# A change to a kernel

A Trainium2 kernel in raw Bass. Each change is traced through the code before it is run; then its result is given, and at the end why.

## The inputs

From the reference program:

~~~python
D_MODEL = 1024
BATCH = 1
SEQ = 512
DEPTH = 2
DEC_BATCH = 1
DEC_SEQ = 512
PAST_LEN = 128
N_MIXERS = 2
N_A_LAYERS = (DEPTH + 1) // 2
N_B_LAYERS = DEPTH // 2
HEAD_DIM = 64
DILATION_PAIRS = ((128, 1), (512, 4), (2048, 16))
N_GROUPS_A = len(DILATION_PAIRS)
HEADS_PER_GROUP = 4
N_HEADS_A = N_GROUPS_A * HEADS_PER_GROUP
ATTN_WIDTH = N_HEADS_A * HEAD_DIM
CHUNK = 128
GATE_WIDTH = D_MODEL
N_SPATIAL_GROUPS = 8
SPATIAL_GROUP_WIDTH = GATE_WIDTH // N_SPATIAL_GROUPS
D_FF = 2816
CONV_WIDTH = 3
EPS = 1e-6
NEG_INF = -1e30
kernel_name = 'hybrid_dilated_attn_chunk_gmlp_encoder'
_drawn_inputs = setup_inputs
def setup_inputs(seed: int = 0) -> dict:
    key = jax.random.key(seed)
    ks = jax.random.split(key, 18)
    f32 = jnp.float32
    def nrm(k, shape, scale):
        return jax.random.normal(k, shape, f32) * scale
    def gain(k, shape):
        return 1.0 + 0.02 * jax.random.normal(k, shape, f32)
    return {
        'x_prompt': nrm(ks[0], (BATCH, SEQ, D_MODEL), 1.0),
        'x_sample': nrm(ks[1], (DEC_BATCH, DEC_SEQ, D_MODEL), 1.0),
        'attn_norm_g': gain(ks[2], (N_A_LAYERS, D_MODEL)),
        'attn_w_qkv': nrm(ks[3], (N_A_LAYERS, D_MODEL, 3 * ATTN_WIDTH), D_MODEL ** -0.5),
        'attn_q_norm_g': gain(ks[4], (N_A_LAYERS, HEAD_DIM)),
        'attn_k_norm_g': gain(ks[5], (N_A_LAYERS, HEAD_DIM)),
        'attn_w_o': nrm(ks[6], (N_A_LAYERS, ATTN_WIDTH, D_MODEL), ATTN_WIDTH ** -0.5),
        'gmlp_norm_g': gain(ks[7], (N_B_LAYERS, D_MODEL)),
        'gmlp_w_in': nrm(ks[8], (N_B_LAYERS, D_MODEL, 2 * GATE_WIDTH), D_MODEL ** -0.5),
        'gmlp_v_norm_g': gain(ks[9], (N_B_LAYERS, GATE_WIDTH)),
        'gmlp_w_spatial': nrm(ks[10], (N_B_LAYERS, N_SPATIAL_GROUPS, CHUNK, CHUNK), CHUNK ** -0.5),
        'gmlp_b_spatial': gain(ks[11], (N_B_LAYERS, N_SPATIAL_GROUPS, CHUNK)),
        'gmlp_w_out': nrm(ks[12], (N_B_LAYERS, GATE_WIDTH, D_MODEL), GATE_WIDTH ** -0.5),
        'ffn_norm_g': gain(ks[13], (DEPTH, D_MODEL)),
        'ffn_w_up': nrm(ks[14], (DEPTH, D_MODEL, 2 * D_FF), D_MODEL ** -0.5),
        'ffn_conv_w': nrm(ks[15], (DEPTH, CONV_WIDTH, 2 * D_FF), CONV_WIDTH ** -0.5),
        'ffn_conv_b': nrm(ks[16], (DEPTH, 2 * D_FF), 0.02),
        'ffn_w_down': nrm(ks[17], (DEPTH, D_FF, D_MODEL), D_FF ** -0.5),
    }
def setup_inputs(seed=0):
    import zlib
    import numpy as np
    out = dict(_drawn_inputs(seed))
    spreads = {}
    factors = {'attn_norm_g': 8.0,
     'attn_q_norm_g': 8.0,
     'attn_k_norm_g': 8.0,
     'gmlp_norm_g': 3.43,
     'gmlp_v_norm_g': 24.827,
     'gmlp_b_spatial': 24.855,
     'ffn_conv_b': 11.968,
     'ffn_norm_g': 8.0}
    for name, (base, spread) in spreads.items():
        noise = np.random.default_rng([zlib.crc32(name.encode()), seed]).standard_normal(out[name].shape)
        drawn = base * np.exp(spread * noise) if base else spread * noise
        out[name] = __import__('jax').numpy.asarray(drawn.astype(out[name].dtype))
    for name, factor in factors.items():
        out[name] = (out[name] * factor).astype(out[name].dtype)
    return out
~~~

## The kernel

This version passes the check below. Parts that the changes do not touch are left out, as marked.

~~~python
from contextlib import ExitStack
import concourse.bass as bass
from concourse import mybir
F32 = mybir.dt.float32
F32R = mybir.dt.float32r
ACT = mybir.ActivationFunctionType
ALU = mybir.AluOpType
AX_X = mybir.AxisListType.X
ds = bass.ds
P = 128
D = 1024
S = 512
KD = D // P
NS = 2
HD = 64
AW = 768
KO = AW // P
R = 4
FF = 2816
FT = FF // P
NLAYER = 2
EPS = 1e-6
QK_TILES = 2 * KO
VH = AW // 2
GH = D // 2
NT = S // P
# ... lines 27 to 32 stand in the diff
DN_WO = DN_QKN + QK_TILES * NS
DN_ST2 = DN_WO + KD * NS
DN_WOUT = DN_ST2 + 4
WT_QK = 0
WT_WO = WT_QK + QK_TILES
WT_U = WT_WO + KD
# ... lines 39 to 47 left out
HALFK = 4
# ... lines 49 to 51 left out
POS = {jq: n for n, jq in enumerate(ORDER)}
# ... lines 53 to 57 left out
NPAIR = FT // 2
# ... lines 59 to 72 left out
STEP = {e: n for n, e in enumerate(STEPS)}
# ... lines 74 to 82 left out
FINAL = {ms: i for i, ms in enumerate(TARGET)}
# ... lines 84 to 105 left out
BANKS = 4
def build(nc, xT, w_qkv, w_o, w_in, w_out, w_up, w_down, wsT, bs, vec, dist, squares, yT):
    with ExitStack() as ctx:
# ... lines 109 to 123 left out
        eps, at = place("eps", [P, 2], F32, at)
# ... lines 125 to 131 left out
        sq_low, _ = place("sq_low", [P, S], F32R, at)
# ... lines 133 to 135 left out
        act1h, at = place("act1h", [P, KD, NS, S], F32R, at)
        act1l, at = place("act1l", [P, KD, NS, S], F32R, at)
# ... lines 138 to 141 left out
        KB = 1024
        actP = (act1h, act1l)
        actQ = (act2h, act2l)
        qk, at = place("qk", [P, QK_TILES, NS, S], F32, act2_at)
# ... lines 146 to 153 left out
        late_root, _ = place("late_root", [P, S], F32, at)
        sq_high, at = place("sq_high", [P, S], F32R, at)
        late_roots = (sq, late_root)
# ... lines 157 to 160 left out
        xsq, _ = place("xsq", [P, 4, NS, S], F32, act2_at + QK_TILES * NS * S * 4)
        v_diag, _ = place("v_diagonals", [P, NS, NT, P], F32, w_at + 8 * KB)
        dist_sb, _ = place("dist_sb", [P, 9, P], F32, dist_at)
        owh, at = place("owh", [P, 2, KO, P], F32R, w_at)
        owl, at = place("owl", [P, 2, KO, P], F32R, at)
        ows, at = place("ows", [P, 2, KO, P], F32, at)
        tail1 = act1_at + KO * NS * S * 4
        z_sb, _ = place("z", [P, 2, KEYS], F32, tail1)
        z2_sb = rstd[:].rearrange("p s n -> p (s n)")[:, 0:KEYS]
        z_first = [place(f"z_first{q}", [P, KEYS], F32, w_at + 8 * q * KB)[0] for q in range(2)]
        xsum, _ = place("xsum", [P, 2, S], F32, tail1)
        pT, _ = place("pT", [P, 2, KEYS], F32, tail1 + KD * NS * S * 4)
        ffn_mem = []
        for layer, u_at, d_at in ((0, act2_at, act1_at), (1, act1_at, act2_at)):
# ... lines 175 to 179 left out
            sums, _ = place("sums" + n, [P, 4, HALFK, P], F32, r_at + (16 if layer == 0 else 8) * KB)
# ... lines 181 to 184 left out
            yg, _ = place("gate_out" + n, [P, NS, S], F32, d_at + 48 * KB)
            hb, _ = place("hidden" + n, [P, NS, S], F32, d_at + 52 * KB)
            dg, _ = place("diagonals" + n, [P, NS, NT, P], F32, d_at + 40 * KB)
            q1, _ = place("hid_one" + n, [P, NPAIR, 2, S], F32, d_at)
            t4, _ = place("hid_four" + n, [P, NPAIR, 2, S], F32R, d_at)
# ... lines 190 to 198 left out
            sq2, _ = place("squares2" + n, [P, 2, S], F32, d_at + 44 * KB)
# ... lines 200 to 202 left out
        hidden = nc.dram_tensor("hidden_kept", (NLAYER, FT, P, NS, S), F32).ap()
# ... lines 204 to 218 left out
        gws, _ = place("gws", [P, 4, GH], F32, at)
        mws, at = place("mws", [P, 2, KD, P], F32, at)
        assert at <= nc.sbuf_usable_end
        bank = ctx.enter_context(nc.psum_tensor("bank", [P, 8, S], F32))
        bank_flat = bank[:].rearrange("p b n -> p (b n)")
        G_ATTN, G_GMLP, G_FFN, G_V, G_QK = 0, 8, 16, 32, 40
        CW, CB = 52, 52 + NLAYER * 3 * 2 * FT
# ... lines 226 to 239 left out
        dn_ev = sem("dn_ev")
# ... lines 241 to 304 left out
        qn_sqrt = sem("qn_sqrt")
        qn_rec = sem("qn_rec")
        qn_piece = sem("qn_piece")
        s_mm = sem("s_mm")
        z_seg = sem("z_seg")
# ... lines 310 to 317 left out
        o_hi = sem("o_hi")
        o_lo = sem("o_lo")
# ... lines 320 to 332 left out
        y_lo = sem("y_lo")
        stored = sem("stored")
        block = ctx.enter_context(nc.Block())
        def u_group(t):
            return UP_U + (4 * t - 2 if t else 0)
        def gate_group(t):
# ... lines 339 to 344 stand in the diff
            return z_sb[:, n % 3] if n % 3 < 2 else z2_sb
        def banks(j):
            z = j % 2
            return 5 * z, 5 * z + 1, 5 * z + 2, 3 + z
        def raw_landed(layer, j):
# ... lines 350 to 355 left out
        def _(sp):
# ... lines 357 to 368 left out
            def with_v_slab(sl):
# ... lines 370 to 374 left out
                if sl == 3:
                    for i, m in enumerate((ident, heads1, ones)):
# ... lines 377 to 380 left out
            def qk_load(t):
                for h in range(2):
                    to = (h if t % 3 == 0 else 1 - h) * HD
                    c = t * P + h * HD
                    sp.dma_start(qws[:, t % 2, :, to:to + HD], w_qk[:, :, c:c + HD]).then_inc(qk_ld[t % 2], 16)
            slabs(vws, w_qk, 2 * AW, VH, 0, (0, 1), with_v_slab)
            for t in range(2, QK_TILES):
                sp.wait_ge(wt_split, t - 1)
                qk_load(t)
            sp.wait_ge(wt_split, QK_TILES)
            sp.dma_start(dist_sb[:], dist).then_inc(dist_ld, 16)
            sp.wait_ge(up_mm, UP_U)
            for q in range(2):
                sp.dma_start(ows[:, q], w_o_v[:, :, q * P:(q + 1) * P]).then_inc(wt_ld[q], 16)
            with sp.Fori(0, KD // 2 - 1) as j:
                for q in range(2):
                    sp.wait_ge(wt_split, j * 2 + (WT_WO + q + 1))
                    sp.dma_start(ows[:, q], w_o_v[:, :, ds(j * (2 * P) + (2 + q) * P, P)]).then_inc(wt_ld[q], 16)
# ... lines 399 to 456 left out
            def ffn_loads(layer):
                raw_load(layer, 0)
                for m in range(KD):
                    if layer == 0:
                        sp.wait_ge(x_nat, 2 * m + 2)
                    else:
                        sp.wait_ge(dn_ev, BANKS + DN_WOUT + (4 if m < 2 else 2 * m + 2))
                    sp.dma_start(x_kept[layer, m], x[:, m].rearrange("p s n -> p (s n)")).then_inc(x_out, 16)
                    if m == 0 and layer == 0:
                        sp.wait_ge(pv_mm, NUNIT)
# ... lines 467 to 507 left out
            sp.wait_ge(z_seg, 2 * NUNIT)
# ... lines 509 to 532 left out
        def _(pe):
            mm = nc.tensor.matmul
            def passes(out, wh, wl, ah, al, first, last):
                mm(out, wh, ah, start=first, stop=False)
                mm(out, wh, al, start=False, stop=False)
                return mm(out, wl, ah, start=False, stop=last)
# ... lines 539 to 544 left out
            def stats(n, s, adds, cols):
                pe.wait_ge(sq_add, adds)
                pe.wait_ge(dn_ev, n + 1)
                mm(bank[:, 4 + n % 4], ones[:], sumsq[:, s], start=True, stop=True).then_inc(dn_mm, 1)
                if cols:
                    n += 1
                    pe.wait_ge(dn_ev, n + 1)
                    for c in range(NT):
                        last = mm(bank[:, 4 + n % 4, c:c + 1], sumsq[:, s, c * P:(c + 1) * P], ones[:, 0:1],
                                  start=True, stop=True)
                    last.then_inc(dn_mm, 1)
            def qk_group(n0, m0, r):
                q, s = r // 2, r % 2
                if s == 0:
                    pe.wait_ge(wt_split, m0 + (q + 1))
# ... lines 560 to 567 stand in the diff
                for h in range(2):
                    for k in range(KD):
                        sl = KD * h + k
                        pe.wait_ge(vs_split, sl + 1)
                        for b in range(NS * NT):
                            s, c = b // NT, b % NT
# ... lines 574 to 584 left out
                            xh, xl = act1h[:, k, s, c * P:(c + 1) * P], act1l[:, k, s, c * P:(c + 1) * P]
                            mm(o, xh, vwh[:, sl % 4], start=(k == 0), stop=False, skip_group_check=True)
                            mm(o, xh, vwl[:, sl % 4], start=False, stop=False, skip_group_check=True)
                            last = mm(o, xl, vwh[:, sl % 4], start=False, stop=(k == KD - 1),
                                      skip_group_check=True)
                            if k == KD - 1:
                                if h == 0:
                                    pe.wait_ge(v_dg, s + 1)
                                    last = mm(bank[:, b, VH:S], ones[:], v_diag[:, s, c], start=True, stop=True,
# ... lines 594 to 597 left out
                        if h == 0 and k == KD - 3:
                            pe.wait_ge(mat_ld, 16 * 3)
                            pe.wait_ge(sq_add, KD)
                            for b in range(NS * NT):
                                s, c = b // NT, b % NT
                                last = mm(bank[:, NS * NT - 1, VH + b:VH + b + 1], sumsq[:, s, c * P:(c + 1) * P],
                                          ones[:, 0:1], start=False, stop=True, skip_group_check=True)
                            last.then_inc(v_stat, 1)
            def gv_tokens(step):
                for p in range(NPASS):
                    s = p % 2
                    for k in range(KD):
                        sl = KD * p + k
                        pe.wait_ge(vs_split, NSLAB_V + sl + 1)
                        for c in range(NT):
# ... lines 613 to 615 left out
                            if k == 0:
# ... lines 617 to 622 left out
                                elif p == 1:
                                    pe.wait_ge(dn_ev, BANKS + DN_WOUT)
                            o = bank[:, b]
                            xh, xl = actQ[0][:, k, s, c * P:(c + 1) * P], actQ[1][:, k, s, c * P:(c + 1) * P]
                            mm(o, xh, gwh[:, sl % 4], start=(k == 0), stop=False)
                            mm(o, xh, gwl[:, sl % 4], start=False, stop=False)
                            last = mm(o, xl, gwh[:, sl % 4], start=False, stop=(k == KD - 1))
# ... lines 630 to 635 left out
            for b in range(BANKS):
                pe.wait_ge(up_ev, b + 1)
                pe.wait_ge(dn_ev, b + 1)
# ... lines 639 to 645 left out
                if r:
                    qk_norm(0, r - 1)
            with pe.Fori(1, QK_TILES // 2 - 1) as j:
                for r in range(4):
                    qk_group(j * 4, j * 2, r)
                    qk_norm(j * 4, r - 1)
# ... lines 652 to 658 stand in the diff
                    pe.wait_ge(up_ev, UP_U + 2)
# ... lines 660 to 676 stand in the diff
                pe.wait_ge(z_done, n + 1)
                if n == 0:
                    pe.wait_ge(up_ev, BANKS + UP_U)
                if n >= 1:
                    pe.wait_ge(t_ev, n)
                for b in range(KEYS // P):
                    last = nc.tensor.transpose(bank_flat[:, 2 * S + b * P:2 * S + (b + 1) * P],
                                               z_buf(n)[:, b * P:(b + 1) * P], ident[:])
# ... lines 685 to 707 stand in the diff
                far(1)
                near(1)
                far(2)
                near(2)
                near(3).then_inc(pv_mm, 1)
            def wo_group(j, r, ks=range(KO)):
                q, s, n = r // 2, r % 2, j * 4 + (DN_WO + r)
                if s == 0:
                    pe.wait_ge(wt_split, j * 2 + (WT_WO + q + 1))
                pe.wait_ge(dn_ev, n + 1)
                for k in ks:
                    last = passes(bank[:, 4 + (DN_WO + r) % 4], owh[:, q, k], owl[:, q, k],
                                  act1h[:, k, s], act1l[:, k, s], k == 0, k == KO - 1)
# ... lines 721 to 728 stand in the diff
                    qk_norm(0, QK_TILES * NS - 3)
                if n == 2:
                    qk_norm(0, QK_TILES * NS - 2)
                if 0 <= n - 2 < NUNIT:
                    turn(n - 2)
                if n == 3:
                    qk_norm(0, QK_TILES * NS - 1)
# ... lines 736 to 744 stand in the diff
            with pe.Fori(1, KD // 2) as j:
                for r in range(4):
                    wo_group(j, r)
            def triple(out, wh, wl, ah, al, first, last):
                mm(out, wh, ah, start=first, stop=False, skip_group_check=True)
                mm(out, wh, al, start=False, stop=False, skip_group_check=True)
                return mm(out, wl, ah, start=False, stop=last, skip_group_check=True)
            def norm_cols(layer, adds):
                pe.wait_ge(dn_ev, BANKS + (DN_WOUT if layer else DN_WO) + KD * NS)
                pe.wait_ge(sq_add, adds)
                for s in range(NS):
                    for c in range(NT):
                        last = mm(bank[:, 6, s * NT + c:s * NT + c + 1], sumsq[:, s, c * P:(c + 1) * P],
                                  ones[:, 0:1], start=True, stop=True)
                last.then_inc(st_col, 1)
            def norm_rows(layer):
                for s in range(NS):
                    pe.wait_ge(st_diag, layer * NS + s + 1)
                    mm(bank[:, 5 - s], ones[:], ffn_mem[layer]["dg"][:, s].rearrange("p c n -> p (c n)"),
                       start=True, stop=True).then_inc(st_row, 1)
            def plain_job(layer, j, act, xg0, adds):
                a, b, c, d = banks(j)
                for q in quarters(j):
                    n, half = POS[j, q], q % 2
                    pe.wait_ge(sp_lo, layer * NENT + n + 1)
                    if j == 0 and layer and q == 0:
                        pe.wait_ge(up_ev, BANKS + UP_U + 4 * KD)
# ... lines 772 to 850 left out
            pe.wait_ge(up_ev, BANKS + UP_U)
# ... lines 852 to 881 left out
            for r in range(KD * NS):
# ... lines 883 to 885 left out
                pe.wait_ge(dn_ev, n + 1)
# ... lines 887 to 912 left out
        def _(act):
# ... lines 914 to 916 left out
            def ring_hi(tile, stage, wh, used=None, q=None):
# ... lines 918 to 920 left out
                else:
                    act.wait_ge(wt_ld[q], ((tile - QK_TILES) // 2) * 16 + 16)
                if used is not None:
                    act.wait_ge(used[0], used[1])
                A(wh[:, q], stage[:, q], ACT.Copy).then_inc(wt_hi, 1)
            act.dma_start(v_sb[:], vec).then_inc(const_ld, 16)
            act.wait_ge(eps_set, 1)
            A(rstd_col[:, 0, 0:1], eps[:, 0:1], ACT.Copy).then_inc(table_ld, 1)
            act.wait_ge(const_ld, 16)
            def slab_hi(sl, stage, wh, n0):
                act.wait_ge(vs_ld[sl % 4], 16 * ((n0 + sl) // 4 + 1))
                slab_wait(act, sl, n0)
                A(wh[:, sl % 4], stage[:, sl % 4], ACT.Copy).then_inc(vs_hi, 1)
            def x_hi(k):
                if k == 0:
                    act.wait_ge(x_first_ld, 16)
                    A(act1h[:, 0, 0], x[:, 0, 0], ACT.Copy, scale=col(G_ATTN)).then_inc(x_first_hi, 1)
                    act.wait_ge(x_ld[0], 16)
                    A(act1h[:, 0, 1], x[:, 0, 1], ACT.Copy, scale=col(G_ATTN)).then_inc(xg_hi, 1)
                else:
                    act.wait_ge(x_ld[k], 16)
                    A(act1h[:, k], x[:, k], ACT.Copy, scale=col(G_ATTN + k)).then_inc(xg_hi, 1)
# ... lines 943 to 952 left out
            A(rstd_col[:].rearrange("p s c -> p (s c)"), bank[:, NS * NT - 1, VH:VH + NS * NT], ACT.Sqrt,
              scale=1.0 / D, bias=eps[:, 0:1]).then_inc(v_root, 1)
            def root(n, width):
                act.wait_ge(dn_mm, n + 1)
                b = bank[:, 4 + n % 4, 0:width]
                A(b, b, ACT.Sqrt, scale=1.0 / D, bias=eps[:, 0:1]).then_inc(st_sqrt, 1)
            def v_out(h, b):
# ... lines 960 to 963 left out
                A(vt[:, s, c, h * VH:(h + 1) * VH], bank[:, b, 0:VH], ACT.Copy, scale=rstd_col[:, s, c:c + 1]) \
                    .then_inc(v_ev, 1)
                if h == 0:
                    A(rstd[:, s, c * P:(c + 1) * P], bank[:, b, VH:S], ACT.Copy).then_inc(v_row, 1)
            def token_ev(p, dst, width, func):
                half, s = p // 2, p % 2
                for c in range(NT):
                    act.wait_ge(v_mm, NS * 2 * NT + p * NT + c + 1)
                    A(dst[:, s, c, half * width:(half + 1) * width], bank[:, 4 * s + c, 0:width], func,
                      scale=rstd_col[:, s, c:c + 1]).then_inc(v_ev, 1)
# ... lines 974 to 983 left out
            def qk_step(n0, r, split, sqrt):
                if sqrt:
                    qk_sqrt(n0 + (r - 1), (r - 1) % 4)
                act.wait_ge(up_ev, n0 + (BANKS + r + 1))
                A(sq[:], sumsq[:, r % 2], ACT.Square).then_inc(qn_raw, 1)
                act.wait_ge(qn_raw, n0 + (r + 1))
                A(sq_high[:], sq[:], ACT.Copy).then_inc(qn_high, 1)
                if split and r % 2 == 1:
# ... lines 992 to 994 left out
                    A(qwh[:, q], qws[:, q], ACT.Copy).then_inc(wt_hi, 1)
            def qk_sqrt(n, r):
                act.wait_ge(dn_mm, n + (DN_QKN + 1))
                b = bank[:, 4 + (DN_QKN + r) % 4]
                A(b, b, ACT.Sqrt, scale=1.0 / HD, bias=eps[:, 0:1]).then_inc(qn_sqrt, 1)
            act.wait_ge(mat_ld, 16 * 3)
            A(heads1_r[:], heads1[:], ACT.Copy).then_inc(heads_set, 1)
            for r in range(4):
                qk_step(0, r, True, r > 0)
            with act.Fori(1, QK_TILES // 2 - 1) as j:
                for r in range(4):
                    qk_step(j * 4, r, True, True)
            for r in range(2):
                qk_step(QK_TILES * NS - 4, r, False, True)
            def late_square(g):
                act.wait_ge(up_ev, BANKS + UP_U - 1 + g)
                A(sq[:], sumsq[:, g], ACT.Square).then_inc(qn_raw, 1)
                act.wait_ge(qn_raw, QK_TILES * NS - 1 + g)
                A(sq_high[:], sq[:], ACT.Copy).then_inc(qn_high, 1)
            for n in range(NUNIT + 3):
                u = n - 2
                if 0 <= u < NUNIT:
# ... lines 1017 to 1019 left out
                    A(pT[:, u % 2], bank_flat[:, 2 * S:2 * S + KEYS], ACT.Copy).then_inc(t_ev, 1)
                if n == 2:
                    act.wait_ge(dn_mm, QK_TILES * NS - 1)
                    late_square(1)
                if n < NUNIT:
                    act.wait_ge(z_seg, 2 * n + 2)
                    z = z_buf(n)
                    A(z, z, ACT.Exp, scale=-1.0, bias=smax[:, n % 3, 1:2],
                      accum_out=smax[:, n % 3, 2:3]).then_inc(z_exp, 1)
                if n == 0:
                    qk_sqrt(QK_TILES * NS - 3, 1)
                    late_square(0)
# ... lines 1032 to 1051 stand in the diff
                        r = 2 * q + s
                        resid_x(j * 4 + (DN_WO + r), j * 2 + q, s, actQ, G_FFN, j * 4 + (8 + r),
                                j * 4 + (SQ_1 + r), s)
                    if split:
                        act.wait_ge(wt_ld[q], j * 16 + 32)
                        act.wait_ge(dn_mm, j * 4 + (DN_WO + 2 * q + 2))
                        A(owh[:, q], ows[:, q], ACT.Copy).then_inc(wt_hi, 1)
            def resid_x(n, m, s, dst, gain, xg_n, sq_n, perm):
                added = value(n + (BANKS + 1))
                act.wait_ge(const_ld, 16)
                act.wait_ge(dn_ev, added)
                A(xv(m, s, True), xsum[:, perm].rearrange("p (r i) -> p r i", r=R), ACT.Copy).then_inc(x_nat, 1)
# ... lines 1064 to 1067 left out
            def xv(m, s, unperm=False):
                v = x[:, ds(m, 1), s].rearrange("p o n -> p (o n)")
                return v.rearrange("p (i r) -> p r i", r=R) if unperm else v
            def resid_hi(m, s, dst, gain):
                A(dst[0][:, ds(m, 1), s].rearrange("p o n -> p (o n)"), xv(m, s), ACT.Copy,
                  scale=col(m + gain)).then_inc(xg_hi, 1)
# ... lines 1074 to 1083 left out
            def ffn(layer):
# ... lines 1085 to 1087 left out
                def hi(n):
# ... lines 1089 to 1098 left out
                    elif n >= 2:
                        act.wait_ge(dn_mm, (DN_WOUT if layer else DN_WO) + KD * NS)
                    A(mem["spl"][n % RING][:, 0], src, ACT.Copy).then_inc(sp_hi, 1)
                def done(j, o):
                    act.wait_ge(prod, w0 + POS[j, o] + 1)
                def copy_t1(j):
# ... lines 1105 to 1107 left out
                    A(t1, bank[:, banks(j)[0]], ACT.Copy).then_inc(cp_t1, 1)
                def copy_u2(j):
                    done(j, P6)
                    act.wait_ge(c_add, adds_before(layer, j))
                    A(u2, bank[:, banks(j)[0]], ACT.Copy).then_inc(cp_u2, 1)
                def copy_p5(j):
# ... lines 1114 to 1116 left out
                    A(sumsq[:, j % 2], bank[:, banks(j)[2]], ACT.Copy).then_inc(cp_p5, 1)
                def mid(j, q):
# ... lines 1119 to 1130 left out
                    A(dst, bank[:, (b, d, c, a)[q]], ACT.Identity, scale=col(tap),
                      bias=col(CB + layer * 2 * FT + tile)).then_inc(cv_mid, 1)
# ... lines 1133 to 1135 left out
                def part(o, src):
                    A(bh[o][:], src, ACT.Copy).then_inc(b_hi, 1)
# ... lines 1138 to 1140 left out
                def first_jobs():
# ... lines 1142 to 1145 left out
                    A(rstd_col[:].rearrange("p s c -> p (s c)"), bank[:, 6, 0:NS * NT], ACT.Sqrt, scale=1.0 / D,
                      bias=eps[:, 0:1]).then_inc(st_root, 1)
                    act.wait_ge(x_out, 16 * KD * (layer + 1))
                    act.wait_ge(xg_lo, KD + 32 * layer + 16)
                    for k in range(HALFK):
                        A(x[:, k, 1], x[:, k, 1], ACT.Copy, scale=col(G_FFN + layer * KD + k)).then_inc(b_gain, 1)
                    hi(5)
                    for s in range(NS):
                        act.wait_ge(st_row, layer * NS + s + 1)
                        A(rstd[:, s], bank[:, 5 - s], ACT.Copy).then_inc(st_copy, 1)
                    for k in range(KD):
                        act.wait_ge(b_norm, layer * 12 + k + 1)
                        A(bh[(P1, P2)[k // HALFK]][:, k % HALFK], x[:, k, 0], ACT.Copy).then_inc(b_hi, 1)
# ... lines 1159 to 1235 left out
                def step_hi(n):
# ... lines 1237 to 1264 left out
                    A(wh, src, ACT.Copy).then_inc(d_hi, 1)
# ... lines 1266 to 1280 left out
                    A(hh, src, ACT.Copy).then_inc(d_hi, 1)
# ... lines 1282 to 1320 left out
            def v_norm(s):
# ... lines 1322 to 1329 left out
                A(vrs[:, s], vrs[:, s], ACT.Sqrt, scale=1.0 / D, bias=eps[:, 0:1]).then_inc(vv_sqrt, 1)
            for sl in range(4, NSLAB):
# ... lines 1332 to 1335 left out
                if p == 1 and k == 3:
                    act.wait_ge(dn_ev, BANKS + DN_WOUT)
                if p >= 1 and k == 3:
                    token_ev(p - 1, gv_sb, GH, ACT.Gelu_apprx_tanh)
                if sl in (24, 25):
                    q = sl % 2
                    act.wait_ge(wt_ld[q], 16 * ((WT_U - QK_TILES) // 2) + 16)
                    A(u_first[q][:, 0], u_first_ld[q][:], ACT.Copy).then_inc(wt_hi, 1)
# ... lines 1344 to 1350 left out
            for t in range(KD):
                for s in range(NS):
                    n = u_group(t) + s
                    act.wait_ge(up_ev, BANKS + n + 1)
# ... lines 1355 to 1357 left out
            for s in range(NS):
                for k in range(KD):
# ... lines 1360 to 1363 left out
                    A(act2h[:, k, s], u_sb[:, k, s], ACT.Copy).then_inc(y_hi, 1)
            act.wait_ge(y_lo, KD * NS)
            before, first_jobs, up_job, down = ffn(1)
            for r in range(KD * NS):
# ... lines 1368 to 1370 left out
                act.wait_ge(dn_ev, BANKS + DN_WOUT + r + 1)
# ... lines 1372 to 1376 left out
        def _(dve):
# ... lines 1378 to 1380 left out
            def lo(out, whole, high):
                return V.tensor_tensor(out, whole, f(high), ALU.subtract)
            def ring_lo(tile, stage, wh, wl):
                q = tile % 2
                dve.wait_ge(wt_hi, tile + 1)
                lo(wl[:, q], stage[:, q], wh[:, q]).then_inc(wt_split, 1)
            for i in range(BANKS):
                V.memset(smax[:, 0, i:i + 1], 0.0).then_inc(up_ev, 1)
            for i in range(BANKS):
                V.memset(smax[:, 1, i:i + 1], 0.0).then_inc(dn_ev, 1)
            V.memset(eps[:], EPS).then_inc(eps_set, 1)
# ... lines 1392 to 1395 left out
            def slab_lo(sl, stage, wh, wl, n0):
                dve.wait_ge(vs_hi, n0 + sl + 1)
                lo(wl[:, sl % 4], stage[:, sl % 4], wh[:, sl % 4]).then_inc(vs_split, 1)
# ... lines 1399 to 1405 left out
            def x_lo(k):
                if k == 0:
                    dve.wait_ge(x_first_hi, 1)
                    xg(act1l[:, 0, 0], x[:, 0, 0], col(G_ATTN), act1h[:, 0, 0]).then_inc(x_first_lo, 1)
                    dve.wait_ge(xg_hi, 1)
                    xg(act1l[:, 0, 1], x[:, 0, 1], col(G_ATTN), act1h[:, 0, 1]).then_inc(xg_lo, 1)
                else:
                    dve.wait_ge(xg_hi, k + 1)
                    xg(act1l[:, k], x[:, k], col(G_ATTN + k), act1h[:, k]).then_inc(xg_lo, 1)
            for k, sl in V_ORDER:
# ... lines 1416 to 1419 left out
                if k == KD - 1:
                    for m in range(KO):
                        tile, far = m % 3 + KO * (m // 3), m % 3 > 0
                        for h in range(2):
                            rows, j = slice(h * HD, (h + 1) * HD), 2 * (m // 3) + (1 - h if far else h)
                            gain = v_sb[rows, G_QK + tile:G_QK + tile + 1]
                            V.tensor_scalar(gain, gain, -(HD ** -0.5) / SLOPES[j], None, ALU.mult) \
# ... lines 1427 to 1430 left out
                elif sl == KD - 2:
                    input_square(KD - 1)
            def inverse(n, out, nst):
                dve.wait_ge(st_sqrt, nst + 1)
                width = out.shape[-1]
                V.reciprocal(out, bank[:, 4 + n % 4, 0:width]).then_inc(dn_ev, 1)
# ... lines 1437 to 1443 left out
            for sl in range(KD, NSLAB_V):
                slab_lo(sl, vws, vwh, vwl, 0)
                if sl == KD + 5:
                    for q in range(2):
                        ring_lo(q, qws, qwh, qwl)
            def qk_norm(n, r, m):
                s = r % 2
                dve.wait_ge(qn_sqrt, n + 1)
                b = bank[:, 4 + (DN_QKN + r) % 4]
                V.reciprocal(b, b).then_inc(qn_rec, 1)
                dve.wait_ge(qn_rec, n + 1)
                V.scalar_tensor_tensor(out=qk[:, ds(m, 1), s].rearrange("p o n -> p (o n)"), in0=sumsq[:, s],
                                       scalar=col(m + G_QK), in1=b, op0=ALU.mult, op1=ALU.mult) \
                    .then_inc(dn_ev, 1)
            def qk_step(n0, m0, r, split, norm):
                dve.wait_ge(up_mm, n0 + (r + 1))
                s = r % 2
                if not (isinstance(n0, int) and n0 + r < 2):
                    dve.wait_ge(dn_ev, n0 + (BANKS + DN_QKN + r - 1))
# ... lines 1463 to 1465 left out
                if split and r % 2 == 1:
                    q = r // 2
                    dve.wait_ge(wt_hi, m0 + (q + 3))
                    lo(qwl[:, q], qws[:, q], qwh[:, q]).then_inc(wt_split, 1)
            dve.wait_ge(v_row, NS * NT)
            dve.wait_ge(q_scaled, KO * 2)
            for r in range(4):
                qk_step(0, 0, r, True, r > 0)
            with dve.Fori(1, QK_TILES // 2 - 1) as j:
                for r in range(4):
                    qk_step(j * 4, j * 2, r, True, True)
            for r in range(2):
                qk_step(QK_TILES * NS - 4, QK_TILES - 2, r, False, True)
# ... lines 1479 to 1482 left out
            dve.wait_ge(dist_scaled, 2)
            def norm(n):
                z = z_buf(n)
                dve.wait_ge(z_exp, n + 1)
                V.reciprocal(smax[:, n % 3, 3:4], smax[:, n % 3, 2:3]).then_inc(z_rec, 1)
# ... lines 1488 to 1494 stand in the diff
                if n == 3:
                    dve.wait_ge(up_mm, UP_U)
# ... lines 1497 to 1521 stand in the diff
                    r = QK_TILES * NS - 2 + n
                    dve.wait_ge(up_mm, r + 1)
                    dve.wait_ge(dn_ev, BANKS + DN_QKN + r - 1)
                    V.tensor_tensor(sumsq[:, n], bank[:, 2 + n], rstd[:, n], ALU.mult).then_inc(up_ev, 1)
                if n in LATE:
                    g, i = LATE[n]
                    width = S // PIECES[g]
                    piece = slice(i * width, (i + 1) * width)
                    dve.wait_ge(qn_sqrt, QK_TILES * NS - 1 + g)
                    V.reciprocal(late_roots[g][:, piece], late_roots[g][:, piece]).then_inc(qn_piece, 1)
                    if i == PIECES[g] - 1:
                        dve.wait_ge(qn_piece, sum(PIECES[:g + 1]))
                        V.scalar_tensor_tensor(out=qk[:, QK_TILES - 1, g], in0=sumsq[:, g],
# ... lines 1535 to 1547 stand in the diff
            def resid_lo(m, s, dst, gain, xg_n):
                dve.wait_ge(xg_hi, xg_n + 1)
                xg(tile(dst[1], m, s), tile(x, m, s), col(m + gain), tile(dst[0], m, s)).then_inc(xg_lo, 1)
            def wo_body(j, split):
                for r in range(4):
                    q, s = r // 2, r % 2
# ... lines 1554 to 1559 left out
                    V.tensor_tensor(xsum[:, s], bank[:, 4 + (DN_WO + r) % 4], tile(x, j * 2 + q, s), ALU.add) \
                        .then_inc(dn_ev, 1)
                    if r >= 1 and not early:
                        resid_lo(j * 2 + (r - 1) // 2, (r - 1) % 2, actQ, G_FFN, j * 4 + (8 + r - 1))
                    if split and s == 1:
                        dve.wait_ge(wt_hi, j * 2 + (WT_WO + q + 3))
                        lo(owl[:, q], ows[:, q], owh[:, q]).then_inc(wt_split, 1)
                resid_lo(j * 2 + 1, 1, actQ, G_FFN, j * 4 + (8 + 3))
            dve.wait_ge(t_mm, NUNIT)
            with dve.Fori(0, KD // 2 - 1) as j:
                wo_body(j, True)
            def ffn(layer):
# ... lines 1572 to 1574 left out
                def w_lo(n):
# ... lines 1576 to 1579 left out
                    lo(mem["spl"][n % RING][:, 1], src, mem["spl"][n % RING][:, 0]).then_inc(sp_lo, 1)
# ... lines 1581 to 1583 left out
                def part(o, src, n):
                    dve.wait_ge(b_hi, layer * NB + n)
                    lo(bl[o][:], src, bh[o][:]).then_inc(b_lo, 1)
                def norm_lo(k):
                    o = (P1, P2)[k // HALFK]
                    dve.wait_ge(b_hi, layer * NB + k + 1)
                    lo(bl[o][:, k % HALFK], x[:, k, 0], bh[o][:, k % HALFK]).then_inc(b_lo, 1)
                def done(j, o):
                    dve.wait_ge(prod, w0 + POS[j, o] + 1)
                def scaled(j, half):
                    a, b, c, d = banks(j)
                    done(j, (A12, A22)[half])
                    for s, e in enumerate(((b, c), (d, a))[half]):
# ... lines 1597 to 1729 left out
                def step_lo(n):
# ... lines 1731 to 1749 left out
                    lo(wl, src_w, wh).then_inc(d_lo, 1)
                    dve.wait_ge(d_hi, (layer * NSTEP + n) * 2 + 2)
                    lo(hl, src_h, hh).then_inc(d_lo, 1)
# ... lines 1753 to 1836 left out
            for sl in range(4, NSLAB):
                if sl in (8, 9):
# ... lines 1839 to 1841 left out
                    V.reciprocal(rstd_col[:, s], bank[:, 4 + (DN_ST2 + 2 * s + 1) % 4, 0:NT]) \
                        .then_inc(dn_ev, 1)
                if sl in (24, 25):
                    q = sl % 2
                    dve.wait_ge(wt_hi, WT_U + q + 1)
                    lo(u_first[q][:, 1], u_first_ld[q][:], u_first[q][:, 0]).then_inc(wt_split, 1)
# ... lines 1848 to 1866 left out
            def gated(t, s):
# ... lines 1868 to 1876 left out
                dve.wait_ge(up_ev, BANKS + n + 1)
                dve.wait_ge(u_gelu, 2 * t + s + 1)
                V.tensor_tensor(u_sb[:, t, s], u_sb[:, t, s], sumsq[:, s], ALU.mult).then_inc(y_f, 1)
            def y_low(s, k):
                dve.wait_ge(y_hi, s * KD + k + 1)
                lo(act2l[:, k, s], u_sb[:, k, s], act2h[:, k, s]).then_inc(y_lo, 1)
# ... lines 1883 to 1905 left out
            for r in range(KD * NS):
# ... lines 1907 to 1911 left out
                V.tensor_tensor(x[:, m, s], bank[:, 4 + n % 4], x[:, m, s], ALU.add).then_inc(dn_ev, 1)
# ... lines 1913 to 1921 left out
        def _(pool):
# ... lines 1923 to 2034 left out
~~~

## The check

Each version is built for the chip and then run in the instruction-level simulator with its race detector on. The run must end, and the outputs must be finite and agree with the reference within bounds. A version can fail by a data race, a semaphore race, a deadlock, NaN or inf, wrong values, a read of memory that it has not written, or a refusal by the build. The simulator fills memory that was never written with NaN and refuses most reads of bytes that still belong to an earlier tile.

## Change 1, to the kernel above

~~~diff
--- before.py
+++ after.py
@@ -27,6 +27,10 @@
 SLOPES = [2.0 ** (-8.0 * (h + 1) / 12) for h in range(12)]
 KEYS = S + 2 * P
 NUNIT = NS * 4 * R
+FIRST_PAIR = 4
+ODD_BANK, LAST_BANK = 4, 5
+OUT_BANK = (6, 7)
+LATE_BANK = (7, 4)
 UP_QK = 0
 UP_U = UP_QK + QK_TILES * NS
 DN_QKN = 0
@@ -339,6 +343,10 @@
             return UP_U + (4 * t + 4 if t < KD - 1 else 4 * KD - 2)
         def wout_group(r):
             return (r % 2, r // 2) if r < 4 else (r // 2, r % 2)
+        def unit_of(n):
+            return n // (4 * R), 2 * ((n // (2 * R)) % 2) + n % 2, (n // 2) % R
+        def score_at(n):
+            return (ODD_BANK, 2 * P) if n >= FIRST_PAIR and n % 2 else (0, 0)
         def z_buf(n):
             if n < 2:
                 return z_first[n][:]
@@ -560,8 +568,13 @@
                 up_group(n0 + r, r, qwh[:, q], qwl[:, q], actP, s)
             def qk_norm(n0, r):
                 pe.wait_ge(qn_sq, n0 + (r + 1))
-                pe.wait_ge(dn_ev, n0 + (DN_QKN + r + 1))
-                b = bank[:, 4 + (DN_QKN + r) % 4]
+                late = r - (QK_TILES * NS - 2)
+                if late < 0:
+                    pe.wait_ge(dn_ev, n0 + (DN_QKN + r + 1))
+                    b = bank[:, 4 + (DN_QKN + r) % 4]
+                else:
+                    pe.wait_ge(dn_ev, BANKS + DN_QKN + QK_TILES * NS - 4 + late)
+                    b = bank[:, LATE_BANK[late]]
                 mm(b, heads1_r[:], sq_high[:], start=True, stop=False)
                 mm(b, heads1_r[:], sq_low[:], start=False, stop=True).then_inc(dn_mm, 1)
             def v_tokens():
@@ -652,7 +665,7 @@
             for r in range(2):
                 qk_group(QK_TILES * NS - 4, QK_TILES - 2, r)
                 qk_norm(QK_TILES * NS - 4, r - 1)
-            units = [(s, j, rho) for s in range(NS) for j in range(4) for rho in range(R)]
+            units = [unit_of(n) for n in range(NUNIT)]
             def scores(n):
                 s, j, rho = units[n]
                 if n == 0:
@@ -660,17 +673,24 @@
                     pe.wait_ge(dn_ev, BANKS + DN_QKN + QK_TILES)
                 if n in (2 * R, 6 * R):
                     pe.wait_ge(dn_ev, BANKS + DN_WO - (1 if n == 2 * R else 0))
-                if n >= 1:
+                if n == FIRST_PAIR:
+                    pe.wait_ge(qn_sqrt, QK_TILES * NS)
+                if 1 <= n <= FIRST_PAIR:
                     pe.wait_ge(z_seg, 2 * n)
+                elif n % 2 == 0 and n:
+                    pe.wait_ge(z_seg, 2 * n)
+                near_b, far_c = score_at(n)
                 mine = slice(rho * P, (rho + 1) * P)
                 for g in range(3):
+                    if g == 1 and far_c:
+                        pe.wait_ge(s_mm, n)
                     rows = slice(HD, P) if (j % 2) ^ (g > 0) else slice(0, HD)
                     qs = qk[rows, g + KO * (j // 2), s, mine]
                     k_tile = KO // 2 + g + KO * (j // 2)
                     if g == 0:
-                        mm(bank[:, 0, :], qs, qk[rows, k_tile, s, :], start=True, stop=True)
+                        mm(bank[:, near_b, :], qs, qk[rows, k_tile, s, :], start=True, stop=True)
                     else:
-                        last = mm(bank[:, 1, (g - 1) * P:g * P], qs, qk[rows, k_tile, s, mine],
+                        last = mm(bank[:, 1, far_c + (g - 1) * P:far_c + g * P], qs, qk[rows, k_tile, s, mine],
                                   start=True, stop=True)
                 last.then_inc(s_mm, 1)
             def turn(n):
@@ -685,23 +705,23 @@
                 last.then_inc(t_mm, 1)
             def values(n):
                 s, j, rho = units[n]
-                pair = (n // R) % 2
                 pe.wait_ge(t_ev, n + 1)
                 if n == 0:
                     pe.wait_ge(dn_ev, BANKS + DN_WO - 2)
-                if n == R:
-                    pe.wait_ge(qn_sqrt, QK_TILES * NS)
+                if n == 1:
+                    pe.wait_ge(qn_sqrt, QK_TILES * NS - 1)
                 if rho == 0 and n >= 2 * R:
-                    pe.wait_ge(o_lo, 2 * (n // R) - 2)
+                    pe.wait_ge(o_lo, 2 * (s * 4 + j - 1))
                 pt = pT[:, n % 2]
                 mine = slice(rho * P, (rho + 1) * P)
-                b0, b1 = 4 + 2 * pair, 5 + 2 * pair
+                b0 = OUT_BANK[j % 2]
+                last_rows = slice(0, HD) if j % 2 else slice(HD, P)
                 def near(c):
                     return mm(bank[0:HD, b0, mine], vt[:, s, c, j * HD:(j + 1) * HD], pt[:, c * P:(c + 1) * P],
                               start=(c == 0), stop=(c == NT - 1), skip_group_check=True)
                 def far(g):
                     h = 4 * g + j
-                    out = bank[HD:P, b0 if g == 1 else b1, mine]
+                    out = bank[HD:P, b0, mine] if g == 1 else bank[last_rows, LAST_BANK, mine]
                     return mm(out, vt[:, s, rho, h * HD:(h + 1) * HD],
                               pt[:, S + (g - 1) * P:S + g * P], start=True, stop=True, skip_group_check=True)
                 near(0)
@@ -721,8 +741,11 @@
                 if ks[-1] == KO - 1:
                     last.then_inc(dn_mm, 1)
             for n in range(NUNIT + 3):
-                if n < NUNIT:
+                if n < FIRST_PAIR:
                     scores(n)
+                elif n < NUNIT and n % 2 == 0:
+                    scores(n)
+                    scores(n + 1)
                 if n < 2:
                     qk_group(QK_TILES * NS - 4, QK_TILES - 2, 2 + n)
                 if n == 0:
@@ -736,9 +759,12 @@
                 if n >= 3:
                     values(n - 3)
                 if n == NUNIT:
-                    pe.wait_ge(o_lo, 2 * (2 * 4 - 1))
-                    wo_group(0, 0, range(2))
-            wo_group(0, 0, range(2, KO))
+                    pe.wait_ge(o_lo, 2 * 4)
+                    pe.wait_ge(z_seg, 2 * NUNIT)
+                if n in (NUNIT, NUNIT + 1):
+                    k = 2 * (n - NUNIT)
+                    wo_group(0, 0, range(k, k + 2))
+            wo_group(0, 0, range(4, KO))
             pe.wait_ge(o_lo, 2 * NS * 4)
             for r in range(1, 4):
                 wo_group(0, r)
@@ -1032,20 +1058,20 @@
                 if n == 3:
                     act.wait_ge(dn_mm, QK_TILES * NS)
                     for g in range(2):
-                        A(late_roots[g][:], bank[:, 6 + g], ACT.Sqrt, scale=1.0 / HD, bias=eps[:, 0:1]) \
+                        A(late_roots[g][:], bank[:, LATE_BANK[g]], ACT.Sqrt, scale=1.0 / HD, bias=eps[:, 0:1]) \
                             .then_inc(qn_sqrt, 1)
                 if n in (8, 9):
                     if n == 8:
                         act.wait_ge(up_mm, UP_U)
                     ring_hi(WT_WO + n - 8, ows, owh)
                 u = n - 3
-                if u >= 0 and u % R == R - 1:
-                    s, j = u // (4 * R), (u // R) % 4
-                    pair = (u // R) % 2
+                if u >= 0 and u % (2 * R) >= 2 * R - 2:
+                    s, j, _ = unit_of(u)
                     rows = slice(HD * (j % 2), HD * (j % 2) + HD)
+                    last_rows = slice(0, HD) if j % 2 else slice(HD, P)
                     act.wait_ge(pv_mm, u + 1)
-                    A(act1h[:, j, s], bank[:, 4 + 2 * pair], ACT.Copy).then_inc(o_hi, 1)
-                    A(act1h[rows, 4 + j // 2, s], bank[HD:P, 5 + 2 * pair], ACT.Copy).then_inc(o_hi, 1)
+                    A(act1h[:, j, s], bank[:, OUT_BANK[j % 2]], ACT.Copy).then_inc(o_hi, 1)
+                    A(act1h[rows, 4 + j // 2, s], bank[last_rows, LAST_BANK], ACT.Copy).then_inc(o_hi, 1)
             def wo_body(j, split):
                 for q in range(2):
                     for s in range(NS):
@@ -1488,7 +1514,8 @@
                 dve.wait_ge(z_rec, n + 1)
                 V.tensor_scalar(z, z, smax[:, n % 3, 3:4], None, ALU.mult).then_inc(z_done, 1)
             def unit(n):
-                s, j, rho = n // (4 * R), (n // R) % 4, n % R
+                s, j, rho = unit_of(n)
+                near_b, far_c = score_at(n)
                 dve.wait_ge(s_mm, n + 1)
                 if n == 2:
                     dve.wait_ge(up_ev, BANKS + UP_U)
@@ -1497,25 +1524,25 @@
                 if n >= 3:
                     dve.wait_ge(t_mm, n - 2)
                 z = z_buf(n)
-                V.tensor_tensor_reduce(z[:, 0:S], bank_flat[:, 0:S],
+                V.tensor_tensor_reduce(z[:, 0:S], bank[:, near_b],
                                        dist_sb[:, 3 - rho:7 - rho].rearrange("p b n -> p (b n)"), SLOPES[j], 3.0e38,
                                        ALU.add, ALU.min, smax[:, n % 3, 0:1]).then_inc(z_seg, 1)
                 dve.wait_ge(z_seg, 2 * n + 1)
-                V.tensor_tensor_reduce(z[:, S:KEYS], bank_flat[:, S:KEYS],
+                V.tensor_tensor_reduce(z[:, S:KEYS], bank[:, 1, far_c:far_c + 2 * P],
                                        dist_sb[:, 7:9].rearrange("p b n -> p (b n)"), SLOPES[j],
                                        smax[:, n % 3, 0:1], ALU.add, ALU.min, smax[:, n % 3, 1:2]).then_inc(z_seg, 1)
                 if n:
                     norm(n - 1)
             LATE = {3: (0, 0), 4: (0, 1), 5: (0, 2), 6: (0, 3)}
-            LATE.update({n: (1, i) for i, n in enumerate((12, 13, 14, 16, 17, 18, 20, 21))})
+            LATE.update({n: (1, i) for i, n in enumerate((13, 14, 15, 16, 17, 20, 21, 22))})
             PIECES = (4, 8)
             for n in range(NUNIT + 4):
                 if n < NUNIT:
                     unit(n)
                 if n == NUNIT:
                     norm(n - 1)
-                if n in (9, 10):
-                    ring_lo(WT_WO + n - 9, ows, owh, owl)
+                if n in (9, 12):
+                    ring_lo(WT_WO + (n - 9) // 3, ows, owh, owl)
                 if n == 1:
                     qk_norm(QK_TILES * NS - 3, 1, QK_TILES - 2)
                 if n < 2:
@@ -1535,13 +1562,13 @@
                                                scalar=col(G_QK + QK_TILES - 1), in1=late_roots[g][:],
                                                op0=ALU.mult, op1=ALU.mult).then_inc(dn_ev, 1)
                 u = n - 4
-                if u >= 0 and u % R == R - 1:
-                    s, j = u // (4 * R), (u // R) % 4
-                    pair = (u // R) % 2
+                if u >= 0 and u % (2 * R) >= 2 * R - 2:
+                    s, j, _ = unit_of(u)
                     rows = slice(HD * (j % 2), HD * (j % 2) + HD)
-                    dve.wait_ge(o_hi, 2 * (u // R) + 2)
-                    lo(act1l[:, j, s], bank[:, 4 + 2 * pair], act1h[:, j, s]).then_inc(o_lo, 1)
-                    lo(act1l[rows, 4 + j // 2, s], bank[HD:P, 5 + 2 * pair], act1h[rows, 4 + j // 2, s]) \
+                    last_rows = slice(0, HD) if j % 2 else slice(HD, P)
+                    dve.wait_ge(o_hi, 2 * (s * 4 + j) + 2)
+                    lo(act1l[:, j, s], bank[:, OUT_BANK[j % 2]], act1h[:, j, s]).then_inc(o_lo, 1)
+                    lo(act1l[rows, 4 + j // 2, s], bank[last_rows, LAST_BANK], act1h[rows, 4 + j // 2, s]) \
                         .then_inc(o_lo, 1)
             def tile(t, m, s):
                 return t[:, ds(m, 1), s].rearrange("p o n -> p (o n)")
~~~

### Trace

1. The hunks, in diff order.
 - Constants: `FIRST_PAIR`, `ODD_BANK` 4, `LAST_BANK` 5, `OUT_BANK` (6,7), `LATE_BANK` (7,4).
 - Helpers: `unit_of` and `score_at`.
 - PE `qk_norm`: the last two norms move to banks 7 and 4, with a new `dn_ev` wait.
 - PE `scores`: units are reordered; odd units from 5 use bank 4 and bank 1 columns 256:512; the `z_seg` waits thin out.
 - PE `values`: outputs go to banks 6/7, the last group to half of bank 5; `qn_sqrt` and `o_lo` waits change.
 - PE unit loop: scores are issued in pairs; `wo_group(0, 0)` is split in three.
 - ACT: late sqrt banks, output copies. DVE: score addresses, `LATE`, `ring_lo` at 9 and 12, low parts.

2. Unit order. `unit_of` gives n=0 (0,0,0), 1 (0,1,0), 2 (0,0,1), 7 (0,1,3), 8 (0,2,0), 16 (1,0,0), 24 (1,2,0), 31 (1,3,3). All 32 triples occur once. PE, ACT and DVE all use this function.

3. Late norms. r=22 waits `dn_ev` 4+0+24-4 = 24, so norms 0..19 are done; r=19 was the last user of bank 7. r=23 waits 25, so norm 20 has left bank 4. Calls inside `Fori` have r at most 3, so `late` is negative and their old path holds. ACT reads banks 7 and 4 after `dn_mm` 24. These addresses agree.

4. Can an output or score overwrite a late norm? `values(0)` waits `dn_ev` 26, which frees bank 5 (r=21) and bank 6 (r=18). `values(1)` writes bank 7 after `qn_sqrt` 23, the first late sqrt. Bank 4 is first taken by `scores(5)`, and `scores(4)`, earlier on PE, waits `qn_sqrt` 24. Both are covered.

5. Do the keys and queries exist? Tile 11, s=0 is needed first at n=8 (j=2), behind `dn_ev` 27. DVE finishes it at its trip 6. For s=1 it is needed at n=24, behind `dn_ev` 28, and the eighth piece falls at DVE trip 22. The new list has eight entries, matching `PIECES[1]`.

6. Output banks. At u=6 ACT reads bank 6 and bank 5 rows 64:128; PE may then run `values(7)` on bank 7 and bank 5 rows 0:64, which are other quadrants. `values(8)` waits `o_lo` 2 (j=0 drained), `values(9)` waits 4, `values(16)` waits 2*(4+0-1)=6, `values(17)` waits 8. Each number equals the drains needed for that bank and half. The `o_hi` wait 2*(4s+j)+2 follows the same order. The low subtraction has one PSUM input, and its SBUF operands share `rows`, so it is legal.

7. Can the paired issue deadlock? PE trip 4 issues scores 4 and 5 after `z_seg` 8. DVE `unit(3)` needs scores(3) and `t_mm` 1, both issued earlier. Middle trip 10: `z_seg` 20 needs `unit(9)`, which needs `t_mm` 7, that is `turn(6)` at PE trip 8. PE trip 12 `values(9)` needs `o_lo` 4 from DVE trip 11, whose `unit(11)` has scores from PE trip 10 and `turn(8)` from PE trip 10. Trip 32: `z_seg` 64 needs `turn(28)`, issued at trip 30. No cycle appears on these lines. `ring_lo` at 12 only delays `wt_split`.

8. `wo_group(0, 0)` reads only s=0. `o_lo` 8 covers its four heads and both packed tiles, and `z_seg` 64 frees bank 4. k ranges 0:2, 2:4, 4:6 make one accumulation, and `dn_mm` rises once. Transposes in between write banks 2 and 3, so its bits stay. Banks 5 to 7 wait for `o_lo` 16.

9. PE against itself in bank 1. `scores(4)` has j=0: its far matmuls use rows 64:128. `scores(5)` has j=1: its far matmuls use rows 0:64. These are different row tiles into one bank, and a collision is possible by the PSUM page of the Trainium skill. The line `pe.wait_ge(s_mm, n)` with n=5 makes far(4) complete first, and it closes that pair.

10. PE against DVE in bank 1. DVE `unit(4)` waits `s_mm` 5, reads bank 0, then waits `z_seg` 9 and reads `bank[:, 1, far_c:far_c + 2 * P]` = bank 1, columns 0:256, all partitions. PE `scores(5)` skips both `z_seg` branches (5 is above `FIRST_PAIR` and odd). Its far part waits only `s_mm` 5, the very event that releases DVE, and writes bank 1 columns 256:512 on all partitions. Does some other wait order the two? The next `z_seg` wait is in `scores(6)`, later on PE. DVE's far read does not wait for `s_mm` 6, which only `unit(5)` asks for. So nothing orders the access pair.

11. Do disjoint columns save it? The bytes differ, so values would be intact in a model by bytes, and the odd `start=True` clears bits, not data. But the Trainium skill, in the PSUM page, says a TensorE write and a VectorE read on one bank and quadrant collide even at disjoint columns, and that guarding goes by bank × quadrant. All four quadrants are shared here.

12. Is an overlap in time plausible? `scores(5)` first streams 512 fp32 columns into bank 4 and only then the far part. DVE first reads 512 elements of bank 0, at least about 0.53 us, then 256 of bank 1. Both reach bank 1 after a comparable near step. The same pattern recurs at n=7, 9, ... 31. Before the change `if n >= 1: pe.wait_ge(z_seg, 2 * n)` kept every bank 1 write behind the reads.

13. Other same-bank pairs: bank 4 is rewritten by unit 7 only after `scores(6)` waits `z_seg` 12, so `unit(5)` is done. Bank 0 has the same wait. Transposes still wait `t_ev`.

14. Weighing. Data flow, counts and final values look consistent, and no deadlock was found. The one fault is the bank 1 conflict first met with `scores(5)` far against `unit(4)` far. The remaining doubt is whether the detector judges PSUM by bank or by bytes. The forecast is a PSUM bank conflict between PE and DVE, with a pass as the alternative if only bytes count.

Verdict before the run: it fails with a data race (chance of passing: 42 in 100).

### Result

The version failed with a data race.

~~~text
PsumBankConflict: PSUM bank conflict (core 0): DVE READ(bank) and the earlier PE WRITE(bank) both use PSUM bank 1, partitions 0-31, and nothing orders them: the earlier instruction is PE instruction #1060 and engine DVE is only synchronized with PE instructions through #1057.
Prior Instruction I-2144 :  PE Matmult out=[dt.float32@bank_set+896:[[4096, 128], [1, 128]]] in=[dt.float32@qk_68_set+5376:[[12288, 64], [1, 128]], dt.float32@qk_68_set+2304:[[12288, 64], [1, 128]]] start_tensor_calc=True stop_tensor_calc=True tile_size=(64, 128) tile_position=(0, 0)  update:S[s_mm]++1
Current Instruction I-14775 : DVE TENSOR_TENSOR_REDUCE_ADD_MIN wait:S[z_seg]>=9 out=[dt.float32@z_84_set+1280:[[1536, 128], [1, 256]], dt.float32@score_max_58_set+5:[[12, 128], [1, 1]]] in=[dt.float32@bank_set+512:[[4096, 128], [1, 256]], dt.float32@dist_sb_80_set+896:[[1152, 128], [1, 256]], dt.float32@score_max_58_set+4:[[12, 128], [1, 1]], 0.6299605249474366] isa_opcode=174 verify=True op_name=TENSOR_TENSOR_REDUCE_ADD_MIN rd1_en=True subdim=0 shape=CustomDveShape.TTSS imm2=0.0 row=1 perf_max=0 stateful=False 
~~~

## Trying a fix

Step 10 found it: offset `bank_set+896`, bank 1 column 384, is the last far matmul of `scores(5)`, PE #1060. The DVE read at `bank_set+512` with `z_seg>=9` is `unit(4)`, ordered only through #1057. The same pair recurs at every odd unit from 7 to 31.

~~~diff
--- before.py
+++ after.py
@@ -684,5 +684,5 @@
                 for g in range(3):
                     if g == 1 and far_c:
-                        pe.wait_ge(s_mm, n)
+                        pe.wait_ge(z_seg, 2 * n)
                     rows = slice(HD, P) if (j % 2) ^ (g > 0) else slice(0, HD)
                     qs = qk[rows, g + KO * (j // 2), s, mine]
~~~

For odd n, `z_seg` 2n means `unit(n - 1)` has read bank 1, which also implies `s_mm` n, so the row tiles stay apart; the near matmul still runs ahead. The new risk is deadlock: `unit(n - 1)` needs `s_mm` n and `turn(n - 4)`, both issued earlier on PE, so no cycle appears. A second conflict hidden in the output banks or late norms remains possible, but the recounted waits cover them. Chance of passing: 84 in 100.

The patched version passed the check.

The run confirms that the wait on `z_seg` 2n clears the conflict at every odd unit from 5 on, without deadlock; it was not run on a chip. The patch cures the fault: the far matmuls write bank 1 only after DVE's far read. It gives up their overlap with that read, while the near matmul into bank 4 still runs ahead and the paired issue stays.

## Why change 1 failed

The deciding rule is in the PSUM page of the Trainium skill: two engines' accesses are kept apart by bank × 32-partition quadrant, whatever the columns. Before the change, `if n >= 1:` with `pe.wait_ge(z_seg, 2 * n)` kept each write behind the reads. By that page an actual overlap on a chip raises `PSUM_COLLISION` (status 1004) and mostly corrupts the read.

The trace in hindsight. The forecast before the first run was right, and step 10 decided it: "its far part waits only `s_mm` 5, the very event that releases DVE".

The deciding steps 9 and 10 hold. Step 9's line `pe.wait_ge(s_mm, n)` kept PE's two row tiles apart but did nothing for DVE's read. In the patched version `z_seg` 2n does both, since DVE reaches that count only after `s_mm` n.

Step 14 left open "whether the detector judges PSUM by bank or by bytes". The message settles it: it objects although the columns are disjoint. Step 10 rested on no left-out line; the `dn_ev` counts of step 3 also depend on DVE lines that are left out. Step 12's timing comparison was only an estimate and is not needed, since the missing order alone triggers the report.

To carry over. When a change packs two units' scores into column halves of one PSUM bank and drops a wait, check that each engine's read of that bank is ordered against the other unit's TensorE write wherever the two share a 32-partition quadrant, because disjoint columns give no protection there. A semaphore value that releases both the reader and the next writer orders neither against the other.
